# A change to a kernel

A Trainium2 kernel in Tile. Each change is traced through the code before it is run; then its result is given, and at the end why.

## The inputs

From the reference program:

~~~python
D_MODEL = 2048
BATCH = 1
SEQ = 128
DEPTH = 2
DEC_BATCH = 1
DEC_SEQ = 512
PAST_LEN = 128
GRID_W = 64
D_MIX = D_MODEL
H_A = 8
DK_A = 128
DV_A = 128
D_A = H_A * DV_A
CONV_K = 5
CHUNK = 64
H_B = 4
NOPE_B = 128
ROPE_B = 64
VD_B = 128
D_B = H_B * VD_B
Q_LORA = 384
KV_LORA = 256
Q_BLOCK = 128
ROPE_BASE = 10000.0
POOL_WINDOWS = (2, 4, 8, 16)
N_POOL = 4
D_C = D_MIX - D_A - D_B
GC = D_C // N_POOL
EPS = 1e-6
IN_SIZES = (D_A, D_A, D_A, D_A, 2 * H_A, 2 * H_A, Q_LORA, KV_LORA, ROPE_B, D_B, D_C, D_C)
IN_COLS = 4 * D_A + 4 * H_A + Q_LORA + KV_LORA + ROPE_B + D_B + 2 * D_C
F32 = jnp.float32
kernel_name = 'hybrid_deltanet_mla_pool_diffusion_step'
_drawn_inputs = setup_inputs
def setup_inputs(seed: int = 0) -> dict:
    key = jax.random.key(seed)
    ks = jax.random.split(key, 26)
    def nrm(k, shape, s):
        return s * jax.random.normal(k, shape, F32)
    dt = jnp.exp(jax.random.uniform(ks[12], (DEPTH, 2, H_A), F32, math.log(1e-3), math.log(1e-1)))
    return {
        'x_prompt': nrm(ks[0], (BATCH, SEQ, D_MODEL), 1.0),
        'x_sample': nrm(ks[1], (DEC_BATCH, DEC_SEQ, D_MODEL), 1.0),
        'cache_ckv': nrm(ks[2], (DEC_BATCH, DEPTH, PAST_LEN, KV_LORA), 1.0),
        'cache_kpe': nrm(ks[3], (DEC_BATCH, DEPTH, PAST_LEN, ROPE_B), 1.0),
        'state_delta_fwd': nrm(ks[4], (DEC_BATCH, DEPTH, H_A, DK_A, DV_A), 0.1),
        'state_delta_bwd': nrm(ks[5], (DEC_BATCH, DEPTH, H_A, DK_A, DV_A), 0.1),
        'c': nrm(ks[6], (DEC_BATCH, D_MODEL), 1.0),
        'c_ctx': nrm(ks[7], (D_MODEL,), 1.0),
        'w_ada': nrm(ks[8], (DEPTH, D_MODEL, 3 * D_MODEL), 0.5 * D_MODEL ** -0.5),
        'b_ada': nrm(ks[9], (DEPTH, 3 * D_MODEL), 0.02),
        'norm_pre': 1.0 + nrm(ks[10], (DEPTH, D_MODEL), 0.02),
        'norm_post': 1.0 + nrm(ks[11], (DEPTH, D_MODEL), 0.02),
        'w_in': nrm(ks[13], (DEPTH, D_MODEL, IN_COLS), D_MODEL ** -0.5),
        'conv_w': nrm(ks[14], (DEPTH, CONV_K, 3 * D_A), CONV_K ** -0.5),
        'a_log': jnp.log(jax.random.uniform(ks[15], (DEPTH, 2, H_A), F32, 1.0, 16.0)),
        'dt_bias': dt + jnp.log(-jnp.expm1(-dt)),
        'o_norm_a': 1.0 + nrm(ks[16], (DEPTH, DV_A), 0.02),
        'q_norm': 1.0 + nrm(ks[17], (DEPTH, Q_LORA), 0.02),
        'kv_norm': 1.0 + nrm(ks[18], (DEPTH, KV_LORA), 0.02),
        'w_uq': nrm(ks[19], (DEPTH, Q_LORA, H_B * (NOPE_B + ROPE_B)), Q_LORA ** -0.5),
        'w_ukv': nrm(ks[20], (DEPTH, KV_LORA, H_B * (NOPE_B + VD_B)), KV_LORA ** -0.5),
        'w_pool': nrm(ks[21], (DEPTH, N_POOL, GC, GC), GC ** -0.5),
        'pool_scale': 1.0 + nrm(ks[22], (DEPTH, D_C), 0.1),
        'w_out': nrm(ks[23], (DEPTH, D_MIX, D_MODEL), D_MIX ** -0.5),
    }
def setup_inputs(seed=0):
    import zlib
    import numpy as np
    out = dict(_drawn_inputs(seed))
    spreads = {}
    factors = {'cache_ckv': 7.607,
     'cache_kpe': 8.0,
     'state_delta_bwd': 2.734,
     'norm_post': 7.169,
     'o_norm_a': 8.0,
     'q_norm': 8.0,
     'kv_norm': 2.975,
     'pool_scale': 3.178}
    for name, (base, spread) in spreads.items():
        noise = np.random.default_rng([zlib.crc32(name.encode()), seed]).standard_normal(out[name].shape)
        drawn = base * np.exp(spread * noise) if base else spread * noise
        out[name] = __import__('jax').numpy.asarray(drawn.astype(out[name].dtype))
    for name, factor in factors.items():
        out[name] = (out[name] * factor).astype(out[name].dtype)
    return out
~~~

## The kernel

This version passes the check below. Parts that the changes do not touch are left out, as marked.

~~~python
import math
from contextlib import ExitStack
import concourse.bass as bass
import concourse.tile as tile
from concourse import mybir
F32 = mybir.dt.float32
F32R = mybir.dt.float32r
I32 = mybir.dt.int32
AF = mybir.ActivationFunctionType
ALU = mybir.AluOpType
AX = mybir.AxisListType
PSUM = bass.MemoryType.PSUM
# ... lines 13 to 15 left out
TP = 128
TS = 512
T = TP + TS
NT = 5
H = 8
HB = 4
EPS = 1e-6
HT = T // 2
MAGIC = 0x5F3759DF
C_QA, C_KA, C_VA, C_ZA = 0, 1024, 2048, 3072
C_BA = 4096
C_CQ = 4128
C_CKV = 4512
C_KPE = 4768
C_ZB = 4832
C_XC = 5344
C_ZC = 5856
KQW = 642
POOLW = 664
SM_SCALE = (128 + 64) ** -0.5
DK_EPS = 128 * EPS
def toff(t):
    return 0 if t == 0 else 2 + 128 * t
class Body:
# ... lines 40 to 45 left out
    def nm(self, s):
        self.n += 1
        return f"{s}_{self.lab}_{self.n}"
    def rsqrt(self, y, x, t):
        v = self.nc.vector
        v.tensor_scalar(t.bitcast(I32), x.bitcast(I32), 1, None, op0=ALU.arith_shift_right)
        v.tensor_scalar(y.bitcast(I32), t.bitcast(I32), -1, MAGIC, op0=ALU.mult, op1=ALU.add)
        for _ in range(3):
            v.tensor_tensor(t, y, y, op=ALU.mult)
            v.scalar_tensor_tensor(t, t, -0.5, x, op0=ALU.mult, op1=ALU.mult)
# ... lines 56 to 63 stand in the diff
        return self.accp.tile([128, 512], F32, tag="acc", name=self.nm("acc"))
    def dram(self, shape, nm):
        return self.drp.tile(shape, F32, name=self.nm(nm))
    def bcast_rows(self, ap2d, n):
        return ap2d.partition_broadcast(n)
    def main(self):
        tc, nc, a = self.tc, self.nc, self.a
        with ExitStack() as es:
            P = lambda *x, **k: es.enter_context(tc.tile_pool(*x, **k))
            self.cp = P(name="const", bufs=1)
            self.hhp = P(name="hh", bufs=32)
            self.wp = P(name="wp", bufs=1)
            self.smp = P(name="smp", bufs=2)
            self.drp = P(name="drp", bufs=1, space=bass.MemoryType.DRAM)
            self.adp = P(name="adp", bufs=1)
            self.consts()
            with tc.tile_pool(name="xy0", bufs=5) as self.xyp, tc.tile_pool(name="psA", bufs=2, space=PSUM) as self.psp:
                with tc.tile_pool(name="ad0", bufs=3) as adx:
                    self.ada_start(adx)
                self.load_x0()
                with tc.tile_pool(name="hst", bufs=2) as self.stp:
                    self.h_phase(0)
            for l in range(DEPTH):
                self.phase_a(l)
                with tc.tile_pool(name=f"xy{l+1}", bufs=5) as self.xyp:
                    self.phase_b(l)
                    if l + 1 < DEPTH:
                        with tc.tile_pool(name=f"psH{l}", bufs=2, space=PSUM) as self.psp, tc.tile_pool(name=f"hst{l}", bufs=2) as self.stp:
                            self.h_phase(l + 1)
    def consts(self):
# ... lines 94 to 96 left out
        self.ident = cs[:, 0:128]
# ... lines 98 to 106 left out
        self.misc = self.cp.tile([128, 20], F32, name="misc")
# ... lines 108 to 115 left out
        with self.tc.tile_pool(name="cst", bufs=2) as st, self.tc.tile_pool(name="cps", bufs=2, space=PSUM) as pp:
# ... lines 117 to 135 left out
            th = st.tile([32, 128], F32, tag="th", name=self.nm("th"))
# ... lines 137 to 142 left out
    def ada_start(self, adx):
        nc, a = self.nc, self.a
        for s in range(8):
            p = self.psp.tile([128, 512], F32, tag="ad", name=self.nm("pad"))
# ... lines 147 to 155 left out
    def ada_block(self, l, b):
        nc, a = self.nc, self.a
        W = 256
        self.lab = f"ada{l}b{b}"
        ac = self.adp.tile([128, 2, W], F32, tag="ac", name=self.nm("ac"), bufs=1)
        for kc in range(8):
            w = self.adp.tile([128, 2, W], F32, tag="w", name=self.nm("adw"), bufs=2)
            nc.sync.dma_start(w, a["w_ada"][l, kc * 256:(kc + 1) * 256, b * W:(b + 1) * W].rearrange("(k p) n -> p k n", p=128))
            for k in range(2):
                kk = kc * 2 + k
                for v in range(2):
                    if kk == 0:
# ... lines 168 to 174 stand in the diff
        nc.sync.dma_start(self.modd[l][:, b * W:(b + 1) * W].unsqueeze(0), o)
    def load_x0(self):
        nc, a = self.nc, self.a
        self.xt = []
        for t in range(NT):
            x = self.xyp.tile([128, D], F32, tag="xy", name=self.nm("xy"))
            nc.sync.dma_start(x, a["x_prompt"][0] if t == 0 else a["x_sample"][0, (t - 1) * 128:t * 128, :])
            self.xt.append(x)
    def h_phase(self, l):
# ... lines 184 to 190 left out
        p = self.psp.tile([128, 512], F32, tag="hp", name=self.nm("hp"))
        nc.tensor.transpose(p[:, :112], r, self.ident[:112, :112])
# ... lines 193 to 206 left out
        rs = self.stp.tile([128, NT], F32, tag="rs", name=self.nm("rs"))
        tt = self.stp.tile([128, NT], F32, tag="tt", name=self.nm("tt"))
# ... lines 209 to 214 left out
        for k in range(NK):
# ... lines 216 to 222 left out
            hf = self.stp.tile([128, T], F32, tag="hf", name=self.nm("hf"))
            nc.vector.tensor_scalar(hf[:, :TP], pb[:, (k % 4) * 128:(k % 4 + 1) * 128], acl[:, 0, k:k + 1], bc[:, 0, k:k + 1], op0=ALU.mult, op1=ALU.add)
            nc.vector.tensor_scalar(hf[:, TP:], pa, acl[:, 1, k:k + 1], bc[:, 1, k:k + 1], op0=ALU.mult, op1=ALU.add)
            hi, lo = self.split_tok(hf)
            self.hh.append(hi)
            self.hl.append(lo)
    def split_tok(self, hf):
        nc = self.nc
        hi = self.hhp.tile([128, T], F32R, tag="hh", name=self.nm("hi"))
        lo = self.hhp.tile([128, T], F32R, tag="hh", name=self.nm("lo"))
        nc.scalar.activation(hi, hf, AF.Copy)
        nc.gpsimd.tensor_tensor(lo, hf, hi.bitcast(F32), op=ALU.subtract)
        return hi, lo
    def wsplit(self, raw):
        nc = self.nc
        hi = self.wp.tile([128, 512], F32R, tag="whi", name=self.nm("whi"), bufs=3)
        lo = self.wp.tile([128, 512], F32R, tag="wlo", name=self.nm("wlo"), bufs=3)
        nc.scalar.activation(hi, raw, AF.Copy)
        nc.gpsimd.tensor_tensor(lo, raw, hi.bitcast(F32), op=ALU.subtract)
        return hi, lo
    def win(self, l, srcs):
        nc, a = self.nc, self.a
        M = sum(n for _, n in srcs)
        pp = [self.acc(), self.acc()]
        for kc in range(2):
            raw = self.wp.tile([128, 8, 128], F32, tag="raw", name=self.nm("raw"), bufs=2)
            o = 0
            for c0, n in srcs:
                nc.sync.dma_start(raw[:, :, o:o + n], a["w_in"][l, kc * 1024:(kc + 1) * 1024, c0:c0 + n].rearrange("(k p) m -> p k m", p=128))
                o += n
            if M < 128:
                nc.gpsimd.memset(raw[:, :, M:128], 0.0)
            for q in range(2):
                hi, lo = self.wsplit(raw[:, q * 4:(q + 1) * 4, :].rearrange("p k m -> p (k m)"))
                for hf in range(2):
                    sl = slice(hf * HT, (hf + 1) * HT)
                    for k in range(4):
                        kk = kc * 8 + q * 4 + k
                        wh, wl = hi[:, k * 128:(k + 1) * 128], lo[:, k * 128:(k + 1) * 128]
                        ph = pp[hf][:, :HT]
                        nc.tensor.matmul(ph, wh, self.hh[kk][:, sl], start=(kk == 0), stop=False)
# ... lines 264 to 278 stand in the diff
        pp = self.win(l, [(c0, 128)])
        cp = self.cpads[self.ncp % len(self.cpads)]
        self.ncp += 1
        nc.scalar.activation(cp[:, 2:130], pp[0][:, 0:128], AF.Copy)
        nc.scalar.activation(cp[:, 132:324], pp[0][:, 128:HT], AF.Copy)
        nc.scalar.activation(cp[:, 324:644], pp[1][:, :HT], AF.Copy)
        ac = self.comp.tile([128, KQW], F32, tag="ac", name=self.nm("ac"), bufs=1)
        w = lambda t: self.cw[:, l, t * 24 + ci:t * 24 + ci + 1]
# ... lines 287 to 338 stand in the diff
        self.lab = f"gate{l}"
        pp = self.win(l, [(C_KPE, 64), (C_BA, 32)])
        gk = self.mp.tile([96, T], F32, tag="mq", name=self.nm("gk"), bufs=2)
        for hf in range(2):
            nc.scalar.activation(gk[:, hf * HT:(hf + 1) * HT], pp[hf][:96, :HT], AF.Copy)
        p = self.ps()
        pv = p[:, :480].rearrange("p (t c) -> p t c", t=NT)
        for t in range(NT):
            nc.tensor.transpose(pv[:, t], gk[:, t * 128:(t + 1) * 128], self.ident[:96, :96])
        gt = self.mp.tile([128, NT, 96], F32, name=self.nm("gt"))
        nc.scalar.activation(gt, pv, AF.Copy)
        self.gt = gt
        nc.sync.dma_start(a["new_kpe"][0, l], gt[:, 0, 0:64])
        self.gcp = self.comp
        G = lambda s: self.comp.tile([128, 16, NT], F32, name=self.nm(s))
        self.BT, self.NGC, self.EGC, self.EGL, self.EKG = G("BT"), G("NGC"), G("EGC"), G("EGL"), G("EKG")
        S = lambda s: self.mp.tile([128, NT, 16], F32, tag="gs", name=self.nm(s), bufs=6)
        e = S("e")
        nc.scalar.activation(e, gt[:, :, 64:80], AF.Exp, scale=-1.0)
        nc.vector.tensor_scalar(e, e, 1.0, None, op0=ALU.add)
        nc.vector.reciprocal(self.BT.rearrange("p c t -> p t c"), e)
        u = S("u")
        nc.vector.tensor_tensor(u, gt[:, :, 80:96], self.dtb[:, l].unsqueeze(1).to_broadcast([128, NT, 16]), op=ALU.add)
# ... lines 362 to 389 left out
        self.gcd = self.dram([2, 80, 128], "gcd")
        for i, src in enumerate((gc, self.EGC)):
# ... lines 392 to 396 left out
    def mla(self, l):
        nc, a, mp = self.nc, self.a, self.mp
# ... lines 399 to 401 left out
        for k in range(3):
            nc.sync.dma_start(wr[:, k], a["w_uq"][l, k * 128:(k + 1) * 128].rearrange("p (h c) -> p h c", h=HB)[:, :, 128:192])
            nc.gpsimd.tensor_scalar(wr[:, k], wr[:, k], self.misc[:, 2 + 3 * l + k:3 + 3 * l + k], 0.0, op0=ALU.mult, op1=ALU.add)
            pp = self.win(l, [(C_CQ + k * 128, 128)])
# ... lines 406 to 416 left out
        tt = self.small([128, NT], "tt")
# ... lines 418 to 422 left out
        for k in range(2):
            pp = self.win(l, [(C_CKV + k * 128, 128)])
# ... lines 425 to 480 left out
        for g0, g1 in ((0, 4), (4, 6)):
# ... lines 482 to 493 left out
        for pr in range(2):
# ... lines 495 to 499 left out
        for hd in range(HB):
            pr, hs = hd // 2, 64 * (hd % 2)
            wq = mp.tile([128, 3, 128], F32, tag="wq", name=self.nm("wq"), bufs=1)
            nc.sync.dma_start(wq, a["w_uq"][l, :, hd * 192:hd * 192 + 128].rearrange("(k p) c -> p k c", p=128))
            for k in range(3):
                nc.gpsimd.tensor_scalar(wq[:, k], wq[:, k], self.misc[:, 2 + 3 * l + k:3 + 3 * l + k], 0.0, op0=ALU.mult, op1=ALU.add)
            wk = mp.tile([128, 2, 256], F32, tag="wk", name=self.nm("wk"), bufs=2)
            nc.sync.dma_start(wk, a["w_ukv"][l, :, hd * 256:(hd + 1) * 256].rearrange("(k p) c -> p k c", p=128))
            qn = mp.tile([128, T], F32, tag="mq", name=self.nm("qn"), bufs=2)
            for hf in range(2):
                p = self.ps()
                for k in range(3):
                    nc.tensor.matmul(p[:, :HT], wq[:, k], cqT[:, k, hf * HT:(hf + 1) * HT], start=(k == 0), stop=(k == 2))
                nc.scalar.activation(qn[:, hf * HT:(hf + 1) * HT], p[:, :HT], AF.Copy)
            kn = mp.tile([128, T + 128], F32, tag="kn", name=self.nm("kn"), bufs=1)
            for hf in range(2):
                p = self.ps()
                for k in range(2):
                    nc.tensor.matmul(p[:, :384], wk[:, k, 0:128], ckv[:, k, hf * 384:(hf + 1) * 384], start=(k == 0), stop=(k == 1))
                nc.scalar.activation(kn[:, hf * 384:(hf + 1) * 384], p[:, :384], AF.Copy)
            v = mp.tile([128, 6, 128], F32, tag="v", name=self.nm("v"), bufs=1)
            for g0, g1 in ((0, 4), (4, 6)):
                p = self.ps()
                for t in range(g0, g1):
# ... lines 524 to 531 stand in the diff
                k0 = 0 if t == 0 else 128
                p = self.ps2()
                parts = [(0, 128)] if t == 0 else [(0, 320), (320, 320)]
                for b, (o, n) in enumerate(parts):
                    nc.tensor.matmul(p[:, b, :n], qn[:, qc], kn[:, k0 + o:k0 + o + n], start=True, stop=False)
                    nc.tensor.matmul(p[:, b, :n], qpT[hs:hs + 64, pr, qc], kpT.rearrange("p t c -> p (t c)")[hs:hs + 64, k0 + o:k0 + o + n], start=False, stop=True)
                nb, n = len(parts), parts[0][1]
                pv = p[:, 0:nb, 0:n]
                mx = self.small([128, 1], "mx")
                sm = self.small([128, 1], "smx")
                nc.vector.tensor_reduce(mx, pv, axis=AX.XY if nb > 1 else AX.XY, op=ALU.max)
                nc.vector.tensor_tensor(mx, mx, nsrq[:, t:t + 1], op=ALU.mult)
                pe = mp.tile([128, T], F32, tag="pe", name=self.nm("pe"), bufs=2)
                pev = pe[:, :nk * 128]
                nc.scalar.activation(pev.rearrange("p (b n) -> p b n", b=nb), pv, AF.Exp, bias=mx, scale=srq[:, t:t + 1], accum_out=sm)
                nc.vector.reciprocal(sm, sm)
                nc.vector.tensor_scalar(pev, pev, sm, None, op0=ALU.mult)
                pt = self.ps2()
                for kt in range(nk):
                    nc.tensor.transpose(pt[:, kt // 4, (kt % 4) * 128:(kt % 4 + 1) * 128], pev[:, kt * 128:(kt + 1) * 128], self.ident)
                pts = mp.tile([128, 5, 128], F32, tag="pts", name=self.nm("pts"), bufs=1)
                n0 = min(nk, 4)
                nc.scalar.activation(pts[:, 0:n0].rearrange("p t c -> p (t c)"), pt[:, 0, 0:n0 * 128], AF.Copy)
                if nk > 4:
                    nc.vector.tensor_copy(pts[:, 4], pt[:, 1, 0:128])
# ... lines 557 to 564 stand in the diff
        nc.gpsimd.memset(self.XT, 0.0)
        self.XA = self.dp.tile([128, NT, 64], F32, name=self.nm("XA"))
        nc.gpsimd.memset(self.XA, 0.0)
    def delta(self, l, h, ins):
        nc, a, dp = self.nc, self.a, self.dp
        v = nc.vector
# ... lines 571 to 630 stand in the diff
        tmp = dp.tile([NP, 256], F32, tag="tmp", name=self.nm("tmp"), bufs=1)
        nc.scalar.dma_start(Tt.rearrange("p j i -> p (j i)"), sd[0].rearrange("a (b j) i -> (a b) (j i)", b=4))
        nc.scalar.dma_start(X.rearrange("p j i -> p (j i)"), a["eyes"])
        for j in range(31):
            n, m = 31 - j, j + 1
            tv = tmp[:, :n * m].rearrange("p (n m) -> p n m", n=n)
            sh = [NP, n, m]
            v.tensor_tensor(tv, Tt[:, j, j + 1:32].unsqueeze(2).to_broadcast(sh), X[:, j, 0:m].unsqueeze(1).to_broadcast(sh), op=ALU.mult)
            v.tensor_tensor(X[:, j + 1:32, 0:m], X[:, j + 1:32, 0:m], tv, op=ALU.add)
# ... lines 640 to 650 stand in the diff
            nc.scalar.dma_start(XTf[q, :, q], sd[1].rearrange("a p c -> p a c")[q])
        Xn = dp.tile([128, 10, 32], F32, tag="Xn", name=self.nm("Xn"), bufs=1)
        nc.scalar.dma_start(Xn, sd[2].rearrange("a p c -> p a c"))
# ... lines 654 to 698 stand in the diff
            for t in range(NT):
                nc.tensor.matmul(p5v[A2, t], T2[C2, t], XT[C2, d, t, C2], start=True, stop=True)
        for d in range(2):
            C2, A2 = HH[1 - d], HH[d]
            if d:
# ... lines 704 to 783 stand in the diff
        pp = self.win(l, [(C_XC + g * 128, 128)])
        W = POOLW
        xp = self.dp.tile([128, W], F32, tag="qg", name=self.nm("xp"), bufs=2)
        for x0, x1 in ((0, 8), (136, 144), (656, 664)):
            nc.gpsimd.memset(xp[:, x0:x1], 0.0)
        nc.scalar.activation(xp[:, 8:136], pp[0][:, 0:128], AF.Copy)
        nc.scalar.activation(xp[:, 144:144 + HT - 128], pp[0][:, 128:HT], AF.Copy)
# ... lines 791 to 797 stand in the diff
            if win == 1:
                l0, h0 = lo + 1, hi
                i0, i1 = cur[:, l0 - 1:h0 - 1], cur[:, l0:h0]
            else:
                s = win // 2
                l0, h0 = lo + s, hi - s
                i0, i1 = cur[:, l0 - s:h0 - s], cur[:, l0 + s:h0 + s]
            nc.gpsimd.tensor_tensor(dst[:, l0:h0], i0, i1, op=ALU.add)
            cur, lo, hi = dst, l0, h0
            win *= 2
        for b0, n in ((8, 128), (144, 512)):
            nc.vector.tensor_tensor(cur[:, b0:b0 + 8], cur[:, b0:b0 + 8], self.edge[:, g, 0:8], op=ALU.mult)
            nc.vector.tensor_tensor(cur[:, b0 + n - 8:b0 + n], cur[:, b0 + n - 8:b0 + n], self.edge[:, g, 8:16], op=ALU.mult)
# ... lines 811 to 823 stand in the diff
            P = lambda *x, **k: es.enter_context(tc.tile_pool(*x, **k))
            self.lab = f"out{l}"
            bp = P(name=f"bp{l}", bufs=1)
            yps = P(name=f"yps{l}", bufs=7, space=PSUM)
            gr = bp.tile([32, 3, 128], F32, name=self.nm("gr"))
            for v in range(2):
                q = slice(16 * v, 16 * v + 16)
# ... lines 831 to 833 left out
            nc.vector.tensor_tensor(gr[:, 0], gr[:, 0], gr[:, 1], op=ALU.add)
# ... lines 835 to 838 left out
            for v in range(2):
                g = bp.tile([128, D], F32, name=self.nm("G"))
                nc.sync.dma_start(g, gd[v].partition_broadcast(128))
                G.append(g)
            oh, ol = [], []
            for k in range(NK):
                of = bp.tile([128, T], F32, tag="of", name=self.nm("of"), bufs=2)
                nc.sync.dma_start(of, self.od[k])
                hi, lo = self.split_tok(of)
# ... lines 848 to 851 left out
            for n in range(4):
                ns = slice(n * 512, (n + 1) * 512)
                yp = [yps.tile([128, 512], F32, tag="y", name=self.nm("yp")) for _ in range(NT)]
                for kc in range(8):
                    raw = self.wp.tile([128, 2, 512], F32, tag="raw", name=self.nm("raw"), bufs=2)
                    nc.sync.dma_start(raw, a["w_out"][l, kc * 256:(kc + 1) * 256, ns].rearrange("(k p) n -> p k n", p=128))
                    for k in range(2):
                        kk = kc * 2 + k
                        hi, lo = self.wsplit(raw[:, k])
# ... lines 861 to 869 left out
            z, rs, tt = (bp.tile([128, NT], F32, name=self.nm(x)) for x in ("z", "rs", "tt"))
# ... lines 871 to 873 left out
            for t in range(NT):
                xr = bp.tile([128, D], F32, tag="xr", name=self.nm("xr"), bufs=2)
                if l == 0:
                    src = a["x_prompt"][0] if t == 0 else a["x_sample"][0, (t - 1) * 128:t * 128, :]
                else:
                    src = self.x1d[t * 128:(t + 1) * 128, :]
                nc.sync.dma_start(xr, src)
                nc.vector.scalar_tensor_tensor(self.xt[t], self.xt[t], rs[:, t:t + 1], xr, op0=ALU.mult, op1=ALU.add)
                if l + 1 < DEPTH:
                    dst = self.x1d[t * 128:(t + 1) * 128, :]
                else:
                    dst = a["y_prompt"][0] if t == 0 else a["y_sample"][0, (t - 1) * 128:t * 128, :]
                nc.sync.dma_start(dst, self.xt[t])
def const_arrays():
# ... lines 888 to 899 left out
    for g, w in enumerate((2, 4, 8, 16)):
        lo = w // 2
        hi = w - 1 - lo
# ... lines 903 to 928 left out
~~~

## The check

Each version is built for the chip and then run in the instruction-level simulator with its race detector on. The run must end, and the outputs must be finite and agree with the reference within bounds. A version can fail by a data race, a semaphore race, a deadlock, NaN or inf, wrong values, a read of memory that it has not written, or a refusal by the build. The simulator fills memory that was never written with NaN and refuses most reads of bytes that still belong to an earlier tile. Tile gives a tile its slot at its first write; tiles of one tag take their slots in the order in which the code first writes them, while other ready work may be reordered; a deadlock over slots is found when the kernel is built. The race detector takes semaphore waits and drains, with what follows from them, as order. Queue order serves between TensorE's matmuls and transposes, except in the row-tile case below; on another engine it does not order a compute instruction's write after an earlier compute instruction's read, whatever the distance. It also counts as data races, when nothing orders them, two engines on one PSUM bank and 32-partition quadrant, reads included; two matmuls from different row tiles of one tiling mode into one bank and quadrant; and two Pool instructions in which different Q7 cores both read or both write the same 16 partitions, the cores being counted from each operand's start partition. A wait on an engine's compute instruction covers its earlier compute instructions. Most reads of SBUF or PSUM bytes last written under another tensor's name are refused, padding included.

## Change 1, to the kernel above

~~~diff
--- before.py
+++ after.py
@@ -56,8 +56,8 @@
             v.scalar_tensor_tensor(y, t, 1.5, y, op0=ALU.add, op1=ALU.mult)
     def small(self, shape, nm="sm", bufs=None):
         return self.smp.tile(shape, F32, tag=f"{nm}{'x'.join(map(str, shape[1:]))}", name=self.nm(nm))
-    def ps(self, w=512):
-        return self.psp.tile([128, 512], F32, tag="ps", name=self.nm("ps"))
+    def ps(self, tag="ps"):
+        return self.psp.tile([128, 512], F32, tag=tag, name=self.nm(tag), bufs=self.psb[tag])
     def ps2(self):
         return self.psp.tile([128, 2, 512], F32, tag="ps2", name=self.nm("ps2"), bufs=1)
     def acc(self):
@@ -168,7 +168,7 @@
                         nc.vector.tensor_scalar(ac[:, v], w[:, k], self.ccol[:, kk, v:v + 1], None, op0=ALU.mult)
                     else:
                         nc.vector.scalar_tensor_tensor(ac[:, v], w[:, k], self.ccol[:, kk, v:v + 1], ac[:, v], op0=ALU.mult, op1=ALU.add)
-        p = self.ps()
+        p = self.adps.tile([128, 512], F32, tag="adp", name=self.nm("adp"))
         nc.tensor.matmul(p[:1, :], self.ones[:, 0:1], ac.rearrange("p v n -> p (v n)"), start=True, stop=True)
         o = ac[0:1]
         nc.vector.tensor_copy(o.rearrange("p v n -> p (v n)"), p[:1, :])
@@ -264,15 +264,14 @@
                         nc.tensor.matmul(ph, wh, self.hl[kk][:, sl], start=False, stop=False)
                         nc.tensor.matmul(ph, wl, self.hh[kk][:, sl], start=False, stop=(kk == NK - 1))
         return pp
-    def silu_gate(self, l, c0, tag, bufs):
+    def silu_gate(self, l, c0):
         nc = self.nc
         pp = self.win(l, [(c0, 128)])
-        th = self.comp.tile([128, KQW], F32, tag="thc", name=self.nm("th"), bufs=1)
-        sz = self.comp.tile([128, T], F32, tag=tag, name=self.nm("sz"), bufs=bufs)
+        sz = self.comp.tile([128, T], F32, tag="sza", name=self.nm("sz"), bufs=2)
         for hf in range(2):
             sl = slice(hf * HT, (hf + 1) * HT)
-            nc.scalar.activation(th[:, sl], pp[hf][:, :HT], AF.Tanh, scale=0.5)
-            nc.vector.scalar_tensor_tensor(sz[:, sl], th[:, sl], 1.0, pp[hf][:, :HT], op0=ALU.add, op1=ALU.mult)
+            nc.scalar.activation(sz[:, sl], pp[hf][:, :HT], AF.Tanh, scale=0.5)
+            nc.vector.scalar_tensor_tensor(sz[:, sl], sz[:, sl], 1.0, pp[hf][:, :HT], op0=ALU.add, op1=ALU.mult)
         return sz
     def conv_tile(self, l, c0, ci, out):
         nc = self.nc
@@ -287,52 +286,51 @@
         nc.vector.tensor_scalar(ac, cp[:, 0:KQW], w(0), None, op0=ALU.mult)
         for t in range(1, 5):
             nc.vector.scalar_tensor_tensor(ac, cp[:, t:t + KQW], w(t), ac, op0=ALU.mult, op1=ALU.add)
-        th = self.comp.tile([128, KQW], F32, tag="thc", name=self.nm("thc"), bufs=1)
-        nc.scalar.activation(th, ac, AF.Tanh, scale=0.5)
-        nc.vector.scalar_tensor_tensor(out, th, 1.0, ac, op0=ALU.add, op1=ALU.mult)
+        nc.scalar.activation(out, ac, AF.Tanh, scale=0.5)
+        nc.vector.scalar_tensor_tensor(out, out, 1.0, ac, op0=ALU.add, op1=ALU.mult)
     def phase_a(self, l):
         tc, nc, a = self.tc, self.nc, self.a
         self.od = [self.dram([128, T], "od") for _ in range(NK)]
         with ExitStack() as es:
             P = lambda *x, **k: es.enter_context(tc.tile_pool(*x, **k))
             self.comp = P(name=f"com{l}", bufs=1)
-            self.psp = P(name=f"psp{l}", bufs=3, space=PSUM)
-            self.accp = P(name=f"accp{l}", bufs=3, space=PSUM)
+            self.accp = P(name=f"accp{l}", bufs=2 if l == 0 else 3, space=PSUM)
+            if l == 0:
+                self.adps = P(name="adps", bufs=1, space=PSUM)
             self.cpads = []
             self.ncp = 0
-            for i in range(2):
+            for i in range(1):
                 c = self.comp.tile([128, 646], F32, name=self.nm("cpad"))
                 for x0, x1 in ((0, 2), (130, 132), (644, 646)):
                     nc.gpsimd.memset(c[:, x0:x1], 0.0)
                 self.cpads.append(c)
-            with tc.tile_pool(name=f"mla{l}", bufs=1) as self.mp:
+            with tc.tile_pool(name=f"mla{l}", bufs=1) as self.mp, tc.tile_pool(name=f"psm{l}", bufs=3, space=PSUM) as self.psp:
+                self.psb = {"ps": 3}
                 self.gates(l)
                 self.mla(l)
-                kq0 = self.head_in(l, 0)
-            with tc.tile_pool(name=f"dl{l}", bufs=1) as self.dp:
+                nxt = self.head_in(l, 0)
+            with tc.tile_pool(name=f"dl{l}", bufs=1) as self.dp, tc.tile_pool(name=f"psd{l}", bufs=1, space=PSUM) as self.psp:
+                self.psb = {"pr": 1, "lv": 1, "rc": 2, "o": 1}
                 self.delta_init(l)
-                nxt = kq0
-                nb = 0
-                lo, hi = (16, 24) if l == 0 else (0, 0)
-                blocks = [(0, b) for b in range(16, 24)] + [(1, b) for b in range(24)] if l == 0 else []
                 for h in range(H):
                     self.delta(l, h, nxt)
                     if h + 1 < H:
                         nxt = self.head_in(l, h + 1)
-                    n1 = len(blocks) * (h + 1) // H
-                    for i in range(nb, n1):
-                        self.ada_block(*blocks[i])
-                    nb = n1
                 for g in range(4):
                     self.pool_group(l, g)
+                if l == 0:
+                    for b in range(16, 24):
+                        self.ada_block(0, b)
+                    for b in range(24):
+                        self.ada_block(1, b)
     def head_in(self, l, h):
         self.lab = f"in{l}h{h}"
         kq = self.comp.tile([128, 2, KQW], F32, tag="kq", name=self.nm("kq"), bufs=2)
         vT = self.comp.tile([128, KQW], F32, tag="vT", name=self.nm("vT"), bufs=1)
         self.conv_tile(l, C_KA + h * 128, 8 + h, kq[:, 0])
+        self.conv_tile(l, C_QA + h * 128, h, kq[:, 1])
         self.conv_tile(l, C_VA + h * 128, 16 + h, vT)
-        self.conv_tile(l, C_QA + h * 128, h, kq[:, 1])
-        sza = self.silu_gate(l, C_ZA + h * 128, "sza", 2)
+        sza = self.silu_gate(l, C_ZA + h * 128)
         return kq, vT, sza
     def gates(self, l):
         nc, a = self.nc, self.a
@@ -524,8 +522,7 @@
                     for k in range(2):
                         nc.tensor.matmul(p[:, (t - g0) * 128:(t - g0 + 1) * 128], ckv[:, k, t * 128:(t + 1) * 128], wk[:, k, 128:256], start=(k == 0), stop=(k == 1))
                 nc.vector.tensor_copy(v[:, g0:g1].rearrange("p t c -> p (t c)"), p[:, :(g1 - g0) * 128])
-            szb = self.silu_gate(l, C_ZB + hd * 128, "sza", 2)
-            ob = self.comp.tile([128, T], F32, tag="oT", name=self.nm("ob"), bufs=1)
+            szb = self.silu_gate(l, C_ZB + hd * 128)
             for t in range(NT):
                 qc = slice(t * 128, (t + 1) * 128)
                 nk = 1 if t == 0 else 5
@@ -557,8 +554,8 @@
                 po = self.ps()
                 for kt in range(nk):
                     nc.tensor.matmul(po[:, :128], v[:, k0 // 128 + kt], pts[:, kt], start=(kt == 0), stop=(kt == nk - 1))
-                nc.vector.scalar_tensor_tensor(ob[:, qc], po[:, :128], 0.5, szb[:, qc], op0=ALU.mult, op1=ALU.mult)
-            nc.sync.dma_start(self.od[8 + hd], ob)
+                nc.vector.scalar_tensor_tensor(szb[:, qc], po[:, :128], 0.5, szb[:, qc], op0=ALU.mult, op1=ALU.mult)
+            nc.sync.dma_start(self.od[8 + hd], szb)
     def delta_init(self, l):
         nc = self.nc
         self.XT = self.dp.tile([128, 2, NT, 128], F32, name=self.nm("XT"))
@@ -571,60 +568,62 @@
         kq, vT, sza = ins
         self.lab = f"d{l}h{h}"
         ident = self.ident
-        ktok = dp.tile([128, NT, 128], F32, tag="ktok", name=self.nm("ktok"), bufs=1)
-        vn = dp.tile([128, NT, 128], F32, tag="vn", name=self.nm("vn"), bufs=1)
-        ss = self.small([128, 2, NT], "ss")
-        for which, src in ((0, kq[:, 0]), (1, vT), (2, kq[:, 1])):
-            for g0, g1 in ((0, 4), (4, 5)):
-                p = self.ps()
-                for t in range(g0, g1):
-                    nc.tensor.transpose(p[:, (t - g0) * 128:(t - g0 + 1) * 128], src[:, toff(t):toff(t) + 128], ident)
-                if which != 1:
-                    for t in range(g0, g1):
-                        j = dp.tile([128, 128], F32, tag="dj", name=self.nm("dj"), bufs=1)
-                        nc.scalar.activation(j, p[:, (t - g0) * 128:(t - g0 + 1) * 128], AF.Square, accum_out=ss[:, which // 2, t:t + 1])
-                if which != 2:
-                    dst = (ktok if which == 0 else vn)[:, g0:g1].rearrange("p t c -> p (t c)")
-                    nc.scalar.activation(dst, p[:, :(g1 - g0) * 128], AF.Copy)
-        z, rs, tt, n05, iz, eo = (self.small([128, NT], x) for x in ("z", "rs", "tt", "n05", "iz", "eo"))
-        v.tensor_scalar(z, ss[:, 0], 4 * EPS, None, op0=ALU.add)
-        self.rsqrt(rs, z, tt)
-        v.scalar_tensor_tensor(n05, z, 0.5, rs, op0=ALU.mult, op1=ALU.mult)
-        v.tensor_tensor(iz, rs, rs, op=ALU.mult)
-        bneg, kgs = self.small([128, 2, NT], "bneg"), self.small([128, 2, NT], "kgs")
-        dh = lambda g: g.rearrange("p (d h) t -> p d h t", d=2)[:, :, h, :]
-        v.scalar_tensor_tensor(bneg, iz.unsqueeze(1).to_broadcast([128, 2, NT]), -1.0, dh(self.BT), op0=ALU.mult, op1=ALU.mult)
-        v.tensor_tensor(kgs, bneg, dh(self.EKG), op=ALU.mult)
-        v.tensor_scalar(eo, ss[:, 1], 4 * EPS, DK_EPS, op0=ALU.add, op1=ALU.mult)
-        nc.gpsimd.tensor_tensor(vn, vn, n05.unsqueeze(2).to_broadcast([128, NT, 128]), op=ALU.mult)
         E = []
         for d in range(2):
-            e = dp.tile([128, POOLW], F32, tag="E", name=self.nm("E"), bufs=2)[:, :T].rearrange("p (t c) -> p t c", t=NT)
+            e = dp.tile([128, POOLW], F32, tag="E", name=self.nm("E"), bufs=4)[:, :T].rearrange("p (t c) -> p t c", t=NT)
             nc.scalar.dma_start(e.rearrange("p t c -> p (t c)"), self.gcd[0].rearrange("(d h t) c -> d h (t c)", d=2, h=8)[d, h].partition_broadcast(128))
             for t in range(NT):
                 v.scalar_tensor_tensor(e[:, t], e[:, t], self.NGC[:, d * 8 + h, t:t + 1], self.mask[d], op0=ALU.add, op1=ALU.add)
             nc.scalar.activation(e, e, AF.Exp)
             E.append(e)
-        M = dp.tile([128, 2, NT, 128], F32, tag="M", name=self.nm("M"), bufs=1)
-        At = dp.tile([128, 2, NT, 128], F32, tag="At", name=self.nm("At"), bufs=2)
-        for t in range(NT):
-            p = self.ps()
+        ktok = dp.tile([128, NT, 128], F32, tag="ktok", name=self.nm("ktok"), bufs=2)
+        vn = dp.tile([128, NT, 128], F32, tag="vn", name=self.nm("vn"), bufs=2)
+        ss = self.small([128, 2, NT], "ss")
+        z, rs, tt, n05, iz, eo = (self.small([128, NT], x) for x in ("z", "rs", "tt", "n05", "iz", "eo"))
+        bneg, kgs = self.small([128, 2, NT], "bneg"), self.small([128, 2, NT], "kgs")
+        dh = lambda g: g.rearrange("p (d h) t -> p d h t", d=2)[:, :, h, :]
+        def to_tok(src, fn):
+            for g0, g1 in ((0, 4), (4, 5)):
+                p = self.ps("pr")
+                for t in range(g0, g1):
+                    nc.tensor.transpose(p[:, (t - g0) * 128:(t - g0 + 1) * 128], src[:, toff(t):toff(t) + 128], ident)
+                fn(p, g0, g1)
+        def sq(w):
+            def f(p, g0, g1):
+                for t in range(g0, g1):
+                    j = dp.tile([128, 128], F32, tag="dj", name=self.nm("dj"), bufs=1)
+                    nc.scalar.activation(j, p[:, (t - g0) * 128:(t - g0 + 1) * 128], AF.Square, accum_out=ss[:, w, t:t + 1])
+            return f
+        def cpy(dst):
+            def f(p, g0, g1):
+                nc.scalar.activation(dst[:, g0:g1].rearrange("p t c -> p (t c)"), p[:, :(g1 - g0) * 128], AF.Copy)
+            return f
+        def kf(p, g0, g1):
+            cpy(ktok)(p, g0, g1)
+            sq(0)(p, g0, g1)
+        to_tok(kq[:, 0], kf)
+        v.tensor_scalar(z, ss[:, 0], 4 * EPS, None, op0=ALU.add)
+        self.rsqrt(rs, z, tt)
+        v.scalar_tensor_tensor(n05, z, 0.5, rs, op0=ALU.mult, op1=ALU.mult)
+        v.tensor_tensor(iz, rs, rs, op=ALU.mult)
+        v.scalar_tensor_tensor(bneg, iz.unsqueeze(1).to_broadcast([128, 2, NT]), -1.0, dh(self.BT), op0=ALU.mult, op1=ALU.mult)
+        v.tensor_tensor(kgs, bneg, dh(self.EKG), op=ALU.mult)
+        At = [dp.tile([128, NT, 128], F32, tag="At", name=self.nm("At"), bufs=4) for _ in range(2)]
+        for t in range(NT):
+            p = self.ps("pr")
             o = toff(t)
             nc.tensor.matmul(p[:, :256], kq[:, 0, o:o + 128], kq[:, :, o:o + 128], start=True, stop=True)
             for d in range(2):
-                v.scalar_tensor_tensor(M[:, d, t], p[:, 0:128], bneg[:, d, t:t + 1], E[d][:, t], op0=ALU.mult, op1=ALU.mult)
-            for d in range(2):
-                v.scalar_tensor_tensor(At[:, d, t], p[:, 128:256], bneg[:, d, t:t + 1], E[d][:, t], op0=ALU.mult, op1=ALU.mult)
-        Mf = M.rearrange("p d t c -> p (d t) c")
+                v.scalar_tensor_tensor(At[d][:, t], p[:, 128:256], bneg[:, d, t:t + 1], E[d][:, t], op0=ALU.mult, op1=ALU.mult)
+                v.scalar_tensor_tensor(E[d][:, t], p[:, 0:128], bneg[:, d, t:t + 1], E[d][:, t], op0=ALU.mult, op1=ALU.mult)
+        M = E
         cd = dp.tile([128, 10, 32], F32, tag="cd", name=self.nm("cd"), bufs=1)
-        cdT = dp.tile([128, NT, 32], F32, tag="cdT", name=self.nm("cdT"), bufs=1)
         for b in range(4):
             q = slice(32 * b, 32 * b + 32)
-            nc.gpsimd.tensor_copy(cd[q], Mf[q, :, q])
-        v.transpose(cdT.rearrange("p t c -> p (t c)"), cd[:, 5:10].rearrange("p t c -> p (t c)"))
+            nc.scalar.activation(cd[q, 0:5], M[0][q, :, q], AF.Copy)
+            v.transpose(cd[q, 5:10], M[1][q, :, q])
         sd = self.drp.tile([3, 10, 128, 32], F32, tag="sd", name=self.nm("sd"), bufs=2)
-        nc.scalar.dma_start(sd[0, 0:5].rearrange("t p c -> p t c"), cd[:, 0:5])
-        nc.scalar.dma_start(sd[0, 5:10].rearrange("t p c -> p t c"), cdT)
+        nc.scalar.dma_start(sd[0].rearrange("t p c -> p t c"), cd)
         NP = 40
         Tt = dp.tile([NP, 32, 32], F32, tag="Tt", name=self.nm("Tt"), bufs=1)
         X = dp.tile([NP, 32, 32], F32, tag="X", name=self.nm("X"), bufs=1)
@@ -640,11 +639,27 @@
         v.tensor_copy(Tt.rearrange("p m i -> p i m"), X)
         av = lambda s, d: sd[s, 5 * d:5 * d + 5].rearrange("a (b j) i -> (a b) (j i)", b=4)
         fl = lambda x, d: x[20 * d:20 * d + 20].rearrange("p j i -> p (j i)")
-        nc.scalar.dma_start(av(1, 0), fl(Tt, 0))
         nc.scalar.dma_start(av(1, 1), fl(X, 1))
         nc.scalar.dma_start(av(2, 0), fl(X, 0))
+        nc.scalar.dma_start(av(1, 0), fl(Tt, 0))
         nc.scalar.dma_start(av(2, 1), fl(Tt, 1))
-        XT = self.XT
+        to_tok(vT, cpy(vn))
+        nc.gpsimd.tensor_tensor(vn, vn, n05.unsqueeze(2).to_broadcast([128, NT, 128]), op=ALU.mult)
+        to_tok(kq[:, 1], sq(1))
+        v.tensor_scalar(eo, ss[:, 1], 4 * EPS, DK_EPS, op0=ALU.add, op1=ALU.mult)
+        qg = []
+        for d in range(2):
+            g = dp.tile([128, POOLW], F32, tag="qg", name=self.nm("qg"), bufs=2)[:, :T]
+            nc.scalar.dma_start(g, self.gcd[1].rearrange("(d h t) c -> d h (t c)", d=2, h=8)[d, h].partition_broadcast(128))
+            nc.gpsimd.tensor_tensor(g[:, 0:128], g[:, 0:128], kq[:, 1, 0:128], op=ALU.mult)
+            nc.gpsimd.tensor_tensor(g[:, 128:], g[:, 128:], kq[:, 1, 130:642], op=ALU.mult)
+            qg.append(g)
+        st = {}
+        for d in range(2):
+            s = dp.tile([128, 128], F32, tag="s", name=self.nm("s"), bufs=6)
+            nc.scalar.dma_start(s, a["state_delta_fwd" if d == 0 else "state_delta_bwd"][0, l, h])
+            st[d] = s
+        XT, XA = self.XT, self.XA
         XTf = XT.rearrange("p d t c -> p (d t) c")
         for b in range(4):
             q = slice(32 * b, 32 * b + 32)
@@ -654,45 +669,44 @@
         for b in range(4):
             q = slice(32 * b, 32 * b + 32)
             d0 = 5 * (b // 2)
-            nc.scalar.dma_start(self.XA[q, :, 32 * (b % 2):32 * (b % 2) + 32], sd[2, d0:d0 + 5].rearrange("a p c -> p a c")[q])
+            nc.scalar.dma_start(XA[q, :, 32 * (b % 2):32 * (b % 2) + 32], sd[2, d0:d0 + 5].rearrange("a p c -> p a c")[q])
         B = [slice(32 * b, 32 * b + 32) for b in range(4)]
         pairs = [[(0, 1), (2, 3)], [(1, 0), (3, 2)]]
-        p1 = self.ps()
-        p1v = p1[:, :160].rearrange("p (t c) -> p t c", t=NT)
+        HH = [slice(0, 64), slice(64, 128)]
+        p1 = self.ps("lv")
+        vw = lambda i: p1[:, 160 * i:160 * (i + 1)].rearrange("p (t c) -> p t c", t=NT)
+        p1v, p3v = vw(0), vw(1)
+        p2 = self.ps("rc")
+        p2v = p2[:, :160].rearrange("p (t c) -> p t c", t=NT)
         for d in range(2):
             for t in range(NT):
                 for A, C in pairs[d]:
-                    nc.tensor.matmul(p1v[B[C], t], M[B[A], d, t, B[C]], Xn[B[A], 5 * d + t], start=True, stop=True)
+                    nc.tensor.matmul(p1v[B[C], t], M[d][B[A], t, B[C]], Xn[B[A], 5 * d + t], start=True, stop=True)
         T1 = dp.tile([128, NT, 32], F32, tag="T1", name=self.nm("T1"), bufs=1)
         v.tensor_copy(T1, p1v)
-        p2 = self.ps()
-        p3 = self.ps()
-        p2v = p2[:, :160].rearrange("p (t c) -> p t c", t=NT)
-        p3v = p3[:, :160].rearrange("p (t c) -> p t c", t=NT)
         for d in range(2):
             A, C = pairs[d][d]
             for t in range(NT):
                 nc.tensor.matmul(p2v[B[C], t], XT[B[C], d, t, B[C]], T1[B[C], t], start=True, stop=True)
+        for d in range(2):
             for A, C in pairs[d]:
                 for t in range(NT):
                     nc.tensor.matmul(p3v[B[A], t], T1[B[C], t], XT[B[C], d, t, B[C]], start=True, stop=True)
-        XA = self.XA
         for d in range(2):
             A, C = pairs[d][d]
             nc.scalar.activation(XA[B[C], :, 32 * (A % 2):32 * (A % 2) + 32], p2v[B[C]], AF.Copy)
         for d in range(2):
             for A, C in pairs[d]:
                 v.tensor_copy(XT[B[A], d, :, B[C]], p3v[B[A]])
-        p4 = self.ps()
+        p4 = self.ps("lv")
         p4v = p4[:, :320].rearrange("p (t c) -> p t c", t=NT)
-        HH = [slice(0, 64), slice(64, 128)]
         for d in range(2):
             C2, A2 = HH[1 - d], HH[d]
             for t in range(NT):
-                nc.tensor.matmul(p4v[C2, t], M[A2, d, t, C2], XA[A2, t], start=True, stop=True)
+                nc.tensor.matmul(p4v[C2, t], M[d][A2, t, C2], XA[A2, t], start=True, stop=True)
         T2 = dp.tile([128, NT, 64], F32, tag="T2", name=self.nm("T2"), bufs=1)
         nc.scalar.activation(T2, p4v, AF.Copy)
-        p5 = self.ps()
+        p5 = self.ps("lv")
         p5v = p5[:, :320].rearrange("p (t c) -> p t c", t=NT)
         for d in range(2):
             C2, A2 = HH[1 - d], HH[d]
@@ -704,80 +718,72 @@
                 nc.scalar.activation(XT[A2, d, :, C2], p5v[A2], AF.Copy)
             else:
                 v.tensor_copy(XT[A2, d, :, C2], p5v[A2])
-        qg = []
-        for d in range(2):
-            g = dp.tile([128, POOLW], F32, tag="qg", name=self.nm("qg"), bufs=2)[:, :T]
-            nc.scalar.dma_start(g, self.gcd[1].rearrange("(d h t) c -> d h (t c)", d=2, h=8)[d, h].partition_broadcast(128))
-            nc.gpsimd.tensor_tensor(g[:, 0:128], g[:, 0:128], kq[:, 1, 0:128], op=ALU.mult)
-            nc.gpsimd.tensor_tensor(g[:, 128:], g[:, 128:], kq[:, 1, 130:642], op=ALU.mult)
-            qg.append(g)
-        Z = dp.tile([128, 2, NT, 128], F32, tag="Z", name=self.nm("Z"), bufs=1)
-        st = {}
-        for d in range(2):
-            s = dp.tile([128, 128], F32, tag="s", name=self.nm("s"), bufs=9)
-            nc.scalar.dma_start(s, a["state_delta_fwd" if d == 0 else "state_delta_bwd"][0, l, h])
-            st[d, 1 if d == 0 else 4] = s
+        rc = [self.ps("rc") for _ in range(2)]
+        po = self.ps("o")
+        Z = {}
+        mo = self.small([128, NT], "mo")
+        nmm = 0
         for step in range(NT):
             for d in range(2):
                 t = 0 if step == 0 else (step if d == 0 else 5 - step)
                 hd = d * 8 + h
                 o = toff(t)
+                ks, zz, su = (rc[d][:, 128 * i:128 * (i + 1)] for i in range(3))
                 rv = dp.tile([128, 128], F32, tag="rv", name=self.nm("rv"), bufs=2)
                 if t == 0:
                     nc.scalar.activation(rv, vn[:, 0], AF.Copy, scale=-1.0)
                 else:
-                    p = self.ps()
-                    nc.tensor.matmul(p[:, :128], kq[:, 0, o:o + 128], st[d, t], start=True, stop=True)
-                    v.scalar_tensor_tensor(rv, p[:, :128], self.EGC[:, hd, t:t + 1], vn[:, t], op0=ALU.mult, op1=ALU.subtract)
-                pz = self.ps()
-                nc.tensor.matmul(pz[:, :128], XT[:, d, t], rv, start=True, stop=True)
-                nc.scalar.activation(Z[:, d, t], pz[:, :128], AF.Copy)
-                if step == NT - 1:
-                    continue
-                kg = dp.tile([128, 128], F32, tag="kg", name=self.nm("kg"), bufs=2)
-                nc.gpsimd.tensor_scalar(kg, ktok[:, t], kgs[:, d, t:t + 1], 0.0, op0=ALU.mult, op1=ALU.add)
-                pu = self.ps()
-                nc.tensor.matmul(pu[:, :128], kg, Z[:, d, t], start=True, stop=True)
-                sn = dp.tile([128, 128], F32, tag="s", name=self.nm("s"), bufs=9)
-                if t == 0:
-                    nc.scalar.activation(sn, pu[:, :128], AF.Copy)
-                    nc.sync.dma_start(a["new_state_fwd" if d == 0 else "new_state_bwd"][0, l, h], sn)
-                else:
-                    v.scalar_tensor_tensor(sn, st[d, t], self.EGL[:, hd, t:t + 1], pu[:, :128], op0=ALU.mult, op1=ALU.add)
-                    st[d, t + 1 if d == 0 else t - 1] = sn
-        pos = []
-        mo = self.small([128, NT], "mo")
-        for g0, g1 in ((0, 1), (1, 5)):
-            p = self.ps()
-            for t in range(g0, g1):
-                pt = p[:, (t - g0) * 128:(t - g0 + 1) * 128]
-                mms = []
+                    nc.tensor.matmul(ks, kq[:, 0, o:o + 128], st[d], start=True, stop=True)
+                    v.scalar_tensor_tensor(rv, ks, self.EGC[:, hd, t:t + 1], vn[:, t], op0=ALU.mult, op1=ALU.subtract)
+                nc.tensor.matmul(zz, XT[:, d, t], rv, start=True, stop=True)
+                Zt = dp.tile([128, 128], F32, tag="Z", name=self.nm("Z"), bufs=4)
+                nc.scalar.activation(Zt, zz, AF.Copy)
+                Z[d] = Zt
+                sn = None
+                if step < NT - 1:
+                    kg = dp.tile([128, 128], F32, tag="kg", name=self.nm("kg"), bufs=2)
+                    nc.gpsimd.tensor_scalar(kg, ktok[:, t], kgs[:, d, t:t + 1], 0.0, op0=ALU.mult, op1=ALU.add)
+                    nc.tensor.matmul(su, kg, Zt, start=True, stop=True)
+                    sn = dp.tile([128, 128], F32, tag="s", name=self.nm("s"), bufs=6)
+                    if t == 0:
+                        nc.scalar.activation(sn, su, AF.Copy)
+                        nc.sync.dma_start(a["new_state_fwd" if d == 0 else "new_state_bwd"][0, l, h], sn)
+                    else:
+                        v.scalar_tensor_tensor(sn, st[d], self.EGL[:, hd, t:t + 1], su, op0=ALU.mult, op1=ALU.add)
+                if t > 0:
+                    pt = po[:, (t - 1) * 128:t * 128]
+                    nc.tensor.matmul(pt, qg[d][:, t * 128:(t + 1) * 128], st[d], start=(nmm == 0), stop=False)
+                    nc.tensor.matmul(pt, At[d][:, t], Zt, start=False, stop=(nmm == 14))
+                    nmm += 2
+                    if sn is not None:
+                        st[d] = sn
+            if step == 0:
+                pt0 = rc[0][:, 384:512]
                 for d in range(2):
-                    if t > 0:
-                        mms.append((qg[d][:, t * 128:(t + 1) * 128], st[d, t]))
-                    mms.append((At[:, d, t], Z[:, d, t]))
-                for i, (x, y) in enumerate(mms):
-                    nc.tensor.matmul(pt, x, y, start=(i == 0), stop=(i == len(mms) - 1))
+                    nc.tensor.matmul(pt0, At[d][:, 0], Z[d], start=(d == 0), stop=(d == 1))
+                otok = dp.tile([128, POOLW], F32, tag="ot", name=self.nm("otok"), bufs=1)[:, :T].rearrange("p (t c) -> p t c", t=NT)
                 j = dp.tile([128, 128], F32, tag="dj", name=self.nm("dj"), bufs=1)
-                nc.scalar.activation(j, pt, AF.Square, accum_out=mo[:, t:t + 1])
-                pos.append(pt)
-        ro = self.small([128, NT], "ro")
+                nc.scalar.activation(j, pt0, AF.Square, accum_out=mo[:, 0:1])
+                v.tensor_copy(otok[:, 0], pt0)
+        for t in range(1, NT):
+            j = dp.tile([128, 128], F32, tag="dj", name=self.nm("dj"), bufs=1)
+            nc.scalar.activation(j, po[:, (t - 1) * 128:t * 128], AF.Square, accum_out=mo[:, t:t + 1])
+        v.tensor_copy(otok[:, 1:5].rearrange("p t c -> p (t c)"), po)
+        ro, tt2 = self.small([128, NT], "ro"), self.small([128, NT], "tt2")
         v.scalar_tensor_tensor(mo, mo, 1.0 / 128, eo, op0=ALU.mult, op1=ALU.add)
-        self.rsqrt(ro, mo, tt)
-        otok = dp.tile([128, POOLW], F32, tag="qg", name=self.nm("otok"), bufs=2)[:, :T].rearrange("p (t c) -> p t c", t=NT)
+        self.rsqrt(ro, mo, tt2)
         for t in range(NT):
             if t % 2:
-                nc.scalar.activation(otok[:, t], pos[t], AF.Copy, scale=ro[:, t:t + 1])
+                nc.scalar.activation(otok[:, t], otok[:, t], AF.Copy, scale=ro[:, t:t + 1])
             else:
-                v.tensor_scalar(otok[:, t], pos[t], ro[:, t:t + 1], None, op0=ALU.mult)
-        oT = self.comp.tile([128, T], F32, tag="oT", name=self.nm("oT"), bufs=1)
+                v.tensor_scalar(otok[:, t], otok[:, t], ro[:, t:t + 1], None, op0=ALU.mult)
         for g0, g1 in ((0, 4), (4, 5)):
-            p = self.ps()
+            p = self.ps("o")
             for t in range(g0, g1):
                 nc.tensor.transpose(p[:, (t - g0) * 128:(t - g0 + 1) * 128], otok[:, t], ident)
             sl = slice(g0 * 128, g1 * 128)
-            v.scalar_tensor_tensor(oT[:, sl], p[:, :(g1 - g0) * 128], self.misc[:, l:l + 1], sza[:, sl], op0=ALU.mult, op1=ALU.mult)
-        nc.sync.dma_start(self.od[h], oT)
+            v.scalar_tensor_tensor(sza[:, sl], p[:, :(g1 - g0) * 128], self.misc[:, l:l + 1], sza[:, sl], op0=ALU.mult, op1=ALU.mult)
+        nc.sync.dma_start(self.od[h], sza)
     def pool_group(self, l, g):
         nc, a = self.nc, self.a
         self.lab = f"pool{l}g{g}"
@@ -791,7 +797,7 @@
         nc.scalar.activation(xp[:, 144 + HT - 128:656], pp[1][:, :HT], AF.Copy)
         cur = xp
         lo, hi = 0, W
-        sb = [self.dp.tile([128, W], F32, tag="E", name=self.nm("psm"), bufs=2) for _ in range(2)]
+        sb = [self.dp.tile([128, W], F32, tag="E", name=self.nm("psm"), bufs=4) for _ in range(2)]
         win = 1
         for lev in range(g + 1):
             dst = sb[lev % 2]
@@ -811,13 +817,12 @@
         nc.vector.scalar_tensor_tensor(cur[:, 8:656], cur[:, 8:656], 1.0 / win, xp[:, 8:656], op0=ALU.mult, op1=ALU.subtract)
         wg = self.dp.tile([128, 128], F32, tag="kg", name=self.nm("wg"), bufs=2)
         nc.sync.dma_start(wg, a["w_pool"][l, g])
-        szc = self.silu_gate(l, C_ZC + g * 128, "sza", 2)
-        oc = self.comp.tile([128, T], F32, tag="oT", name=self.nm("oc"), bufs=1)
+        szc = self.silu_gate(l, C_ZC + g * 128)
         for (b0, n, o0) in ((8, 128, 0), (144, 512, 128)):
-            p = self.ps()
+            p = self.ps("pr")
             nc.tensor.matmul(p[:, :n], wg, cur[:, b0:b0 + n], start=True, stop=True)
-            nc.vector.scalar_tensor_tensor(oc[:, o0:o0 + n], p[:, :n], self.misc[:, 12 + 4 * l + g:13 + 4 * l + g], szc[:, o0:o0 + n], op0=ALU.mult, op1=ALU.mult)
-        nc.sync.dma_start(self.od[12 + g], oc)
+            nc.vector.scalar_tensor_tensor(szc[:, o0:o0 + n], p[:, :n], self.misc[:, 12 + 4 * l + g:13 + 4 * l + g], szc[:, o0:o0 + n], op0=ALU.mult, op1=ALU.mult)
+        nc.sync.dma_start(self.od[12 + g], szc)
     def phase_b(self, l):
         tc, nc, a = self.tc, self.nc, self.a
         with ExitStack() as es:
~~~

### Trace

1. Hunks in order.
 - `ps(tag)`: PSUM tile per tag, count from `self.psb`.
 - `ada_block`: own tile, tag `adp`, pool `adps`.
 - `silu_gate`, `conv_tile`: tanh goes into the output; tag `thc` is gone.
 - `phase_a`: `accp` 2 or 3, `adps` 1, pools `psm`/`psd`, one cpad, ada blocks after the pool groups; `head_in` runs K, Q, V.
 - `mla`: output into `szb`.
 - `delta` front: `E` bufs 4 doubles as `M`, `ktok`/`vn` 2, `At` list, strided `v.transpose` into `cd`.
 - Middle: V/Q transposes moved down, `qg` and states moved up.
 - Levels: p1 and p3 share one bank; tags `lv`, `rc`.
 - Recurrence: `rc[d]` holds ks/zz/su, `po` accumulates outputs, `ot` holds them.
 - `pool_group`: `pr`, `E` bufs 4, output into `szc`.

2. PSUM banks. Layer 0, mla: accp 2 + adps 1 + ps 3 + ps2 2 = 8. Layer 1: 3 + 3 + 2 = 8. Delta: pr 1 + lv 1 + rc 2 + o 1 = 5, plus 3 outer = 8. All fit. `psb` is set before `gates`. The part of `h_phase` that fetches its PSUM tiles is partly left out; its printed line uses `self.psp.tile` directly.

3. SBUF per partition. `dl`: ktok/vn +5120, M -5120, E +5312, Z -3072, s -1536, cdT -640, ot +2656: +2720. `com`: thc -2568, oT -2560, cpad -2584: -7712. The total shrinks; only a small `tt2` is added to `smp`.

4. Does accp with 2 slots deadlock at layer 0? `win` takes two; `conv_tile` drains both by three activations, `silu_gate` by tanh and product, before the next `win`. A `win` whose results were held across another would have needed four slots against the old three. The drains in mla's CQ/CKV loops are left out. The printed ones close it.

5. In-place tanh: `activation(out, ac, AF.Tanh...)` then `scalar_tensor_tensor(out, out, 1.0, ac...)` gives (tanh+1)*ac, as before. The gate does the same with one PSUM input. In mla each `szb[:, qc]` is read and overwritten by the same instruction, and the DMA follows all five. With a single cpad the next copies wait for the five convolution reads; the zero columns 0:2, 130:132, 644:646 lie outside 2:130, 132:324, 324:644.

6. Ada blocks: 8 of layer 0 and 24 of layer 1, the same 32. They are traced before `phase_b(0)` and `h_phase(1)`, and `adps` is still open. Closed.

7. E as M. For each t: `At[d][:, t]` reads `E[d][:, t]`, then E is overwritten by p*bneg*E with the same access pattern for input and output. Is E needed raw later? No: At for that t is done, and d=0 does not touch E[1]. Two E tiles per head with four slots: head h+1 fills two others, head h+2 waits for the p4 matmuls of head h, earlier in code order.

8. Diagonal blocks. Before: gpsimd gathered them, then one blockwise transpose over [128, 160]. Now `v.transpose(cd[q, 5:10], M[1][q, :, q])` on [32, 5, 32], input step 128 between blocks, output dense, both in quadrant b. Taken in blocks, cd[32b+i, 5+t, j] = M[1][32b+j, t, 32b+i], the old value. Is a three-dimensional operand accepted by the builder? The Trainium skill gives a 32×32 block transpose SBUF to SBUF and does not say anything against a strided pattern; both dims per block are 32. The old line flattened its operands, so this remains an uncertainty. The DMA `sd[0]` now reads all ten blocks, all written by ScalarE (0:5) and VectorE (5:10) over four quadrants.

9. `to_tok`. K: ktok copied and squares to `ss[:, 0]`; z reads only that half. V: copied to vn, then scaled by n05. Q: squares into `ss[:, 1]`, then eo. `pr` has one slot, each tile drained by ScalarE or VectorE before the next first write. `n05` exists before vn is scaled.

10. p1/p3 in one bank. p1 has columns 0:160, p3 160:320. T1 reads all of p1 before any p3 matmul can run, since p3 takes T1 as operand. Row tiles: in p1 quadrant 1 is written from rows of quadrant 0, quadrant 0 from 1, 3 from 2, 2 from 3. In p3, d=0 writes quadrant 0 from rows 1 and 2 from 3; d=1 writes 1 from 0 and 3 from 2. The row tile per quadrant is the same, so no cross-row-tile conflict. Start flags clear bits only, and nothing accumulates here. p4 takes `lv` after p3's readers, p5 after T2.

11. `rc`: p2, rc[0], rc[1] over two slots. p2 is first written, rc[0] takes the second slot, rc[1] waits for the XA copies of p2, which precede it. The next head's p2 waits for rc[0]'s last reader. No cycle.

12. Recurrence. Step 0: t=0 for both d; rv from vn, zz, Zt, su, sn goes to `new_state`, and `st[d]` stays the initial state. Step 1: d=0 t=1, d=1 t=4, ks from the initial state, as the old st[0,1] and st[1,4]. `sn` is computed, po uses the old `st[d]`, then `st[d] = sn`. Step 4: t=4 and t=1, `sn = None`. The mapping is right. `s` has six slots: two live states, two new ones and the step-0 outputs, released by their DMAs; no holder needs a later write of that tag beyond six.

13. po bits. Regions in order: t=1,4,2,3,3,2,4,1. nmm=0 starts, clearing the whole bank over four quadrants; region 3's first matmul at nmm=2 has start False with bits clear, so it overwrites, then accumulates. That is the Trainium skill's PSUM idiom: first_mm only on the first matmul there, disjoint columns. nmm reaches 14 at step 4 d=1, whose second matmul stops. Each region gets four terms: qg and At for both d. No other start=True touches that bank until readers finish.

14. pt0 sits in rc[0] columns 384:512. Matmul d=0 starts, d=1 accumulates; can a start into rc[0] fall between? The step-1 ks comes after both in code, and same-bank TensorE accesses keep queue order. Then ScalarE squares and VectorE copies pt0: two readers in one bank, and ks writes the bank afterwards; Tile serialises same-bank pairs of two engines within a tensor. The same closes po's squares against `v.tensor_copy(otok[:, 1:5]...)`.

15. Ending: mo[:, 0] from step 0, 1..4 afterwards, all five before ro. otok is scaled in place, transposed into `o` after po is drained, multiplied into sza. `ot` with one slot: the next head writes after this head's transposes. All otok columns 0:640 are written. No PSUM pair of inputs on VectorE, no PSUM on gpsimd; the partition-sliced gpsimd copies are gone.

16. Weighing. No certain fault was met. The riskiest semantic access is the start=False first write to po's regions, closed by `start=(nmm == 0)` on a whole bank. The remaining doubt is the builder's handling of the strided three-dimensional transpose, a refusal if anything. The forecast is a pass.

Verdict before the run: it passes the check (chance of passing: 77 in 100).

### Result

The version passed the check.

## Why change 1 passed

A near version failed with a data race:

~~~text
PsumBankConflict: PSUM bank conflict (core 0): PE WRITE(lv_d0h0_665_3679) and the earlier PE WRITE(lv_d0h0_665_3679) both use PSUM bank 4, partitions 64-95, and nothing orders them: the earlier instruction is PE instruction #2406 and engine PE is only synchronized with PE instructions through #2394. PSUM collision: two Tensor Engine matmuls from different row tiles (stationary operands at SBUF partitions 64 and 96, tiling mode 32x32) write the same PSUM bank quadrant (partitions 64-95 and 64-95) without ordering. The PE array runs different row tiles of one tiling mode concurrently; on trn2 this is NRT error 1004 (PSUM_COLLISION) at 4 or more fp32 columns per matmul and silently wrong sums a [cut]
~~~

From that version to this one:

~~~diff
--- before.py
+++ after.py
@@ -676,5 +676,7 @@
         p1 = self.ps("lv")
         vw = lambda i: p1[:, 160 * i:160 * (i + 1)].rearrange("p (t c) -> p t c", t=NT)
-        p1v, p2v, p3v = vw(0), vw(1), vw(2)
+        p1v, p3v = vw(0), vw(1)
+        p2 = self.ps("rc")
+        p2v = p2[:, :160].rearrange("p (t c) -> p t c", t=NT)
         for d in range(2):
             for t in range(NT):
~~~

The delicate place is the bank shared by `p1v` and `p3v`. Recounted from `pairs`, the p1 matmuls write quadrant 1 from stationary rows of quadrant 0, 3 from 2, 0 from 1 and 2 from 3. The p3 matmuls write exactly the same quadrants from the same row tiles, and `v.tensor_copy(T1, p1v)` stands between the two groups.

The p2 matmuls differ. They write `B[C]` from `XT[B[C], d, t, B[C]]`: quadrant 1 from partition 32, quadrant 2 from partition 64. p3 writes quadrant 2 from partition 96 and quadrant 1 from partition 0. Both groups need only T1 and XT, so nothing on another engine orders p2 before p3.

The near version put `p2v` in `vw(1)` of the same tile. Its message names that collision: stationary operands at 64 and 96, both writing partitions 64-95 of the `lv` bank. The quadrant 1 pair is likely a second one; the message does not name it. The line `p2 = self.ps("rc")` gives p2 its own bank.

The deciding rule, that queue order does not serve across row tiles of one tiling mode in one bank and quadrant, is in the message, and the Trainium skill's PSUM page states it too. Before the change p1, p2 and p3 each had their own `ps` tile.

On a chip. No chip run of this version is shown, and a pass in the simulator leaves that open.

The trace in hindsight. The forecast was right. Step 10 decided most of it: its p1/p3 quadrant map recounts correctly, and T1 separates the groups. Step 11 handled p2 only as a slot question and never set its row tiles (32 and 64) against those of p3 (0 and 96), so the reason for p2's separate bank was missed.

Step 13 is false in its own t labels: "region 3's first matmul at nmm=2". At nmm=2 the tile is t=4; t=3 first comes at nmm=6. Its conclusion stands, since both find cleared bits and have start False.

The pass settles for the builder and simulator the strided `v.transpose` of step 8 and the slot counts of steps 4, 11 and 12. Steps 2 and 4 admitted resting partly on left-out lines.

To carry over. When small-tile matmul results are merged into one PSUM bank, list for every matmul the stationary start partition and the output quadrant. Groups of one tiling mode that reach one quadrant from different row tiles need a real wait between them, of the kind that T1 gives p1 and p3, or an explicit drain, or separate banks, as p2 has.
